# A change to a kernel

A Trainium2 kernel in raw Bass. Each change is traced through the code before it is run; then its result is given, and at the end why.

## The inputs

From the reference program:

~~~python
D_MODEL = 1024
BATCH = 1
SEQ = 256
DEPTH = 1
HEAD_DIM = 64
ROPE_THETA = 10000.0
EPS = 1e-6
NEG_INF = -1e30
DIL_GROUPS = ((128, 1), (512, 4), (2048, 16))
N_DIL_GROUPS = 3
DIL_HEADS_PER_GROUP = 4
DIL_HEADS = N_DIL_GROUPS * DIL_HEADS_PER_GROUP
DIL_WIDTH = DIL_HEADS * HEAD_DIM
DIL_OUT = DIL_HEADS_PER_GROUP * HEAD_DIM
DIFF_HEADS = D_MODEL // (2 * HEAD_DIM)
DIFF_QK_WIDTH = DIFF_HEADS * 2 * HEAD_DIM
DIFF_V_WIDTH = DIFF_HEADS * 2 * HEAD_DIM
DIFF_Q_BLOCK = 128
N_BRANCHES = 2
GATE_WIDTH = N_BRANCHES * D_MODEL
IN_WIDTH = 3 * DIL_WIDTH + 2 * DIFF_QK_WIDTH + DIFF_V_WIDTH + GATE_WIDTH
IN_SPLITS = (DIL_WIDTH, 2 * DIL_WIDTH, 3 * DIL_WIDTH,
             3 * DIL_WIDTH + DIFF_QK_WIDTH,
             3 * DIL_WIDTH + 2 * DIFF_QK_WIDTH,
             3 * DIL_WIDTH + 2 * DIFF_QK_WIDTH + DIFF_V_WIDTH)
PEER_HEADS = 8
PEER_N_KEYS = 128
PEER_N_EXPERTS = PEER_N_KEYS * PEER_N_KEYS
PEER_TOPK = 16
PEER_QUERY_DIM = 256
PEER_CHUNK = 128
CHUNK = 64
def setup_inputs(seed=0):
    out = dict(first_inputs(seed))
    for name, value in second_inputs(seed + 1).items():
        if name != "x":
            out[name + "_2"] = value
    return out
def setup_inputs(seed=0):
    import zlib
    import numpy as np
    out = dict(_drawn_inputs(seed))
    spreads = {}
    factors = {'norm1_g': 4.375,
     'b_gate': 6.56,
     'qn_a': 7.009,
     'kn_a': 8.0,
     'qn_b': 7.135,
     'kn_b': 8.0,
     'lam_q1': 2.89,
     'lam_q2': 8.0,
     'lam_k2': 4.349,
     'subln_g': 4.967,
     'norm2_g': 2.798,
     'hgrn_norm_2': 3.943,
     'xattn_norm_2': 7.337,
     'mem_norm_2': 3.67,
     'b_group_2': 23.988,
     'b_expert_2': 45.721,
     'final_norm_2': 8.021,
     'ffn_norm_2': 7.932}
    for name, (base, spread) in spreads.items():
        noise = np.random.default_rng([zlib.crc32(name.encode()), seed]).standard_normal(out[name].shape)
        drawn = base * np.exp(spread * noise) if base else spread * noise
        out[name] = __import__('jax').numpy.asarray(drawn.astype(out[name].dtype))
    for name, factor in factors.items():
        out[name] = (out[name] * factor).astype(out[name].dtype)
    return out
~~~

## The kernel

This version passes the check below. Parts that the changes do not touch are left out, as marked.

~~~python
import concourse.bass as bass
from concourse import mybir
from contextlib import ExitStack
import math
P = 128
S = 256
TT = S // P
D = 1024
DC = D // P
HD = 64
A_SLOTS, A_GROUPS = 4, 3
A_HEADS = A_SLOTS * A_GROUPS
# ... lines 13 to 30 left out
RH = 4
# ... lines 32 to 34 left out
N_EXP, N_GRP, PER_GRP = 16, 4, 4
FE = 512
UW = 2048
# ... lines 38 to 52 left out
U_WO = U_PB + 4
U_WQ = U_WO + 4
# ... lines 55 to 63 left out
EARLY, KEPT = 18, 6
# ... lines 65 to 67 left out
def at_u(i):
    return U_PEER + i if i < EARLY else U_PEER + 2 * EARLY + max(0, 2 * (i - EARLY) - 1)
# ... lines 70 to 75 left out
def splits(u):
    return u if u < WHOLE_1 else u - WHOLE
SLOTS = P
N_BLK = N_GRP + 1
STEPS = N_BLK * PER_GRP
M_UNITS = 6 * STEPS
RAW_RING, W_RING = 6, 4
def m_in(s):
    return 0 if s == 0 else 6 * s - 2
def m_down(s):
    return m_in(s + 1) + 4 if s + 1 < STEPS else M_UNITS - 2
def is_gate(m):
    return m < M_UNITS - 2 and m % 6 in (4, 5) or m < 2
# ... lines 89 to 96 left out
def hybrid_block_then_mixer_memory_moe_kernel(nc, io):
    f32, f32r = mybir.dt.float32, mybir.dt.float32r
    i32, u32 = mybir.dt.int32, mybir.dt.uint32
    ALU, ACT, AX = mybir.AluOpType, mybir.ActivationFunctionType, mybir.AxisListType
    ctx = ExitStack()
    with ctx:
        def sb(name, shape, dt=f32):
            return ctx.enter_context(nc.sbuf_tensor(name, shape, dt))
        def sem(name):
            return ctx.enter_context(nc.semaphore(name))
        raw = sb("raw", [P, 2, UW])
        whi = sb("whi", [P, 2, UW], f32r)
        with nc.sbuf_tensor("spare", [P, 2, UW], f32) as spare_tensor:
            spare = spare_tensor
        wlo = sb("wlo", [P, 2, UW], f32r)
        X = sb("X", [P, TT, D])
        H = sb("H", [P, TT, D])
        thi = sb("thi", [P, DC, S], f32r)
        tlo = sb("tlo", [P, DC, S], f32r)
        with nc.sbuf_tensor("MOD", [P, 6 * D], f32) as mod_tensor:
            MOD = mod_tensor
        y_parts = sb("y_parts", [P, 2, D], f32r)
        to_tok = sb("to_tok", [P, N_BLK, S], f32r)
        mod_rest = sb("mod_rest", [P, 4 * D - N_BLK * S])
        MID = sb("MID", [P, 7168])
        with nc.sbuf_tensor("h2T", [P, DC, S], f32) as h2T_tensor:
            h2T = h2T_tensor
        phi = sb("phi", [P, 2, 512], f32r)
        plo = sb("plo", [P, 2, 512], f32r)
        ident = sb("ident", [P, P])
        iota = sb("iota", [P, S])
        SM = sb("SM", [P, 280])
# ... lines 129 to 132 left out
        ps = ctx.enter_context(nc.psum_tensor("ps", [P, 8, 512], f32))
# ... lines 134 to 154 left out
        mid = MID[:, :]
        mod = MOD[:, :].rearrange("p (m d) -> p m d", m=6)
        sh1, sc1, g1, sh2, sc2, g2 = (mod[:, m, :] for m in range(6))
# ... lines 158 to 175 left out
        gain = mid[:, 6144:7168]
# ... lines 177 to 197 left out
        shift_rows = mid[:, 4096:4096 + P]
        shift_spread = mid[:, 4224:4224 + D].rearrange("p (c n) -> p c n", c=DC)
# ... lines 200 to 224 left out
        act_s = [mid[:, 4096 + i * 512:4608 + i * 512] for i in range(2)]
# ... lines 226 to 266 left out
        r_cmp = mid[:, 384:384 + TT * 80].rearrange("p (t g a b) -> p t g a b", t=TT, g=5, a=4)
        r_tie = mid[:, 576:576 + TT * 80].rearrange("p (t g a b) -> p t g a b", t=TT, g=5, a=4)
        r_rank = mid[:, 768:808].rearrange("p (t n) -> p t n", t=TT)
        r_sel = mid[:, 832:872].rearrange("p (t n) -> p t n", t=TT)
        r_low = mid[:, 896:912].rearrange("p (a b) -> p a b", a=4)
# ... lines 272 to 278 stand in the diff
        dest = mid[:, 1032:1034]
        over4, over1 = mid[:, 1036:1040], mid[:, 1040:1041]
# ... lines 281 to 286 left out
        before = lup
        ones_m = mid[:, 4224:4352]
# ... lines 289 to 296 left out
        unit_hi, unit_split, unit_used = sem("unit_hi"), sem("unit_split"), sem("unit_used")
        x_loaded, c_loaded, rows_loaded, gain_loaded = (
            sem("x_loaded"), sem("c_loaded"), sem("rows_loaded"), sem("gain_loaded"))
# ... lines 300 to 309 left out
        tile_done, shift_ready = sem("tile_done"), sem("shift_ready")
# ... lines 311 to 325 left out
        gate_shift, gate_exp, routed, route_tr, route_in = (
            sem("gate_shift"), sem("gate_exp"), sem("routed"), sem("route_tr"), sem("route_in"))
        oa_ready, ob_ready, g_full, g_free = sem("oa_ready"), sem("ob_ready"), sem("g_full"), sem("g_free")
        g_spilled, g_loaded = [sem("g_spilled0"), sem("g_spilled1")], sem("g_loaded")
        h2_joined, s_spilled, s_loaded = sem("h2_joined"), [sem("s_spilled0"), sem("s_spilled1")], [sem(f"s_loaded{k}") for k in range(4)]
        gelu_done, w_done, w_hi, w_lo = sem("gelu_done"), sem("w_done"), sem("w_hi"), sem("w_lo")
        z_sig, f_ready, f_log, lev_d, lev_exp, lev_qk, lev_full, lev_free = (
            sem("z_sig"), sem("f_ready"), sem("f_log"), sem("lev_d"), sem("lev_exp"), sem("lev_qk"),
            sem("lev_full"), sem("lev_free"))
        conv_ready, conv_hi, conv_lo, ro_full, ro_sq, ro_ms, ro_std = (
            sem("conv_ready"), sem("conv_hi"), sem("conv_lo"), sem("ro_full"),
            sem("ro_sq"), sem("ro_ms"), sem("ro_std"))
        x_bias, x_norm, xo_full, xo_hi, xo_lo = (
            sem("x_bias"), sem("x_norm"), sem("xo_full"), sem("xo_hi"), sem("xo_lo"))
        hf_tr, hf_even, hf_odd = sem("hf_tr"), sem("hf_even"), sem("hf_odd")
        r_full = sem("r_full")
        grp_ready, grp_counted, over_ready = sem("grp_ready"), sem("grp_counted"), sem("over_ready")
# ... lines 343 to 345 left out
        m_hi, m_lo, m_used = sem("m_hi"), sem("m_lo"), sem("m_used")
# ... lines 347 to 398 left out
        def _(sp):
# ... lines 400 to 406 left out
            sp.dma_start(X[:, :, :], io["x"].rearrange("(t p) d -> p t d", p=P)).then_inc(x_loaded, 16)
            for k in range(2):
                sp.dma_start(raw[:, k, :], stream[DC + k, :, :]).then_inc(raw_loaded[k], 16)
            def stream_units(first, last, whole):
                with sp.Fori(first // 2, last // 2) as i:
                    for k in range(2):
                        sp.wait_ge(unit_split, 2 * i + (k - 1 - whole - DC))
# ... lines 414 to 417 left out
            for u in range(late + 1, U_PA + 3):
                sp.wait_ge(unit_split, u - 1 - DC)
# ... lines 420 to 425 left out
            for u in range(WHOLE_0 + 2, resume):
# ... lines 427 to 430 left out
                if u - 2 in APART:
                    sp.wait_ge(raw_loaded[u % 2], landed(u - 2))
                    sp.wait_ge(unit_used, u - 4 - SPLIT_U + 1)
                elif u - 2 < WHOLE_1:
                    sp.wait_ge(unit_used, u - 2 - SPLIT_U + 1)
                else:
                    sp.wait_ge(unit_split, splits(u - 2) + 1 - DC)
                sp.dma_start(raw[:, u % 2, :], stream[apart.get(u, u), :, :]).then_inc(raw_loaded[u % 2], 16)
            stream_units(resume, U_MOE, WHOLE)
            def load(m, unit):
                if m >= RAW_RING:
                    sp.wait_ge(m_lo, halves_before(m - RAW_RING, 1) + 1)
                elif m >= 4:
                    sp.wait_ge(unit_split, splits(U_MOE) + m - 5 - DC)
# ... lines 445 to 468 left out
        def _(pool):
# ... lines 470 to 473 left out
            nc.gpsimd.memset(ident[:, :], 0.0).then_inc(pool_chain, 1)
# ... lines 475 to 477 left out
            def load_gain(j):
                pool.dma_start(gain, io["gains"][j, :].partition_broadcast(P)).then_inc(gain_loaded, 16)
            load_gain(0)
            pool.wait_ge(unit_used, 2)
# ... lines 482 to 485 left out
            pool.wait_ge(rows_ready, ROWS[T_OB])
            load_gain(1)
# ... lines 488 to 493 stand in the diff
                pool.wait_ge(g_spilled[b], 16 * (S // GC // 2))
            for b in range(2):
# ... lines 496 to 528 left out
        def _(act):
            chain = [0]
            def mark(ins):
                chain[0] += 1
                ins.then_inc(act_chain, 1)
            def settle():
                act.wait_ge(act_chain, chain[0])
            def hi(u, off=0, at=None, at_off=None):
# ... lines 537 to 539 left out
                if s >= 2:
                    act.wait_ge(unit_used, s - 1 + off)
                nc.scalar.activation(whi[:, u % 2, :], raw_of(u), ACT.Copy).then_inc(unit_hi, 1)
            def used(u, off=0):
                act.wait_ge(unit_used, u - SPLIT_U + 1 + off)
# ... lines 545 to 547 left out
            def norm(j, src, ready, counts):
# ... lines 549 to 551 left out
                for t in range(TT):
                    act.wait_ge(ready, counts[t])
# ... lines 554 to 572 left out
            def tr_high(t, first=0, groups=None):
                for k in range(T_GROUPS[t]) if groups is None else groups:
# ... lines 575 to 577 left out
                    nc.scalar.activation(thi[:, chunks, tokens], ps[:, tr_bank(t, k), :].rearrange(
                        "p (c t) -> p c t", t=tokens.stop - tokens.start), ACT.Copy).then_inc(tr_hi, 1)
# ... lines 580 to 670 left out
            def b_copy(h):
                act.wait_ge(heads_tr, h + 1)
                nc.scalar.activation(b_pT[h % 2], ps[:, 4, :], ACT.Copy).then_inc(heads_trT, 1)
# ... lines 674 to 729 left out
            def early_act(i):
# ... lines 731 to 733 left out
                nc.scalar.activation(early_in(i), ps[:, early_bank(i), :], ACT.Gelu).then_inc(gelu_done, 1)
                if i >= KEPT:
                    act.wait_ge(gelu_done, i + 1)
# ... lines 737 to 743 left out
            for q in range(3):
                act.wait_ge(route_tr, q + 1)
                nc.scalar.activation(routeT[:, q, :], ps[:, 4 + q, 0:S], ACT.Copy).then_inc(route_in, 1)
            early_act(FIRST - 1)
            for n in range(S // GT):
                c, k = n // (GC // GT), n % (GC // GT)
                act.wait_ge(g_full, n + 1)
                got = (ps[:, 4 + 2 * (n % 2):6 + 2 * (n % 2), :].rearrange("p a n -> p (a n)")
                       .rearrange("p (t j) -> p j t", j=N_KEYS))
                nc.scalar.activation(G[:, :, n * GT:(n + 1) * GT], got[:, 0:2 * NB, :], ACT.Copy).then_inc(g_free, 1)
                if k == 0 and c >= 2:
                    act.wait_ge(g_spilled[c % 2], 16 * (c // 2))
                nc.scalar.activation(g_stage[c % 2][:, :, k * GT:(k + 1) * GT], got[:, 2 * NB:, :],
                                     ACT.Copy).then_inc(g_free, 1)
# ... lines 758 to 767 left out
            def gated_high(i, off=0, source=None):
                act.wait_ge(w_done, i + 1 + off)
                nc.scalar.activation(phi[:, i % 2, :], act_w[i % 2] if source is None else source, ACT.Copy
                                     ).then_inc(w_hi, 1)
            def expert_act(i, off=0):
                used(at_u(i), 2 * off)
                nc.scalar.activation(act_s[i % 2], ps[:, 4 + i % 2, :], ACT.Gelu).then_inc(gelu_done, 1)
                gated_high(i, off)
            for i in range(EARLY):
                if i >= 2:
                    hi(at_v(i))
                gated_high(i, 0, early_out(i))
            hi(at_u(EARLY))
            hi(at_u(EARLY + 1))
            hi(at_v(EARLY))
            expert_act(EARLY)
            hi(at_u(EARLY + 2))
# ... lines 785 to 815 left out
            nc.scalar.activation(conv_phi, conv_y, ACT.Copy).then_inc(conv_hi, 1)
# ... lines 817 to 872 left out
            def x_copy(h):
                act.wait_ge(heads_tr, B_HEADS + h + 1)
                nc.scalar.activation(x_pT[h].rearrange("p k t -> p (k t)"), ps[:, 4 + h, :], ACT.Copy).then_inc(heads_trT, 1)
            def x_out(h):
                act.wait_ge(xo_full, h + 1)
                nc.scalar.activation(thi[:, 2 * h:2 * h + 2, :].rearrange("p c t -> p (c t)"),
                                     ps[:, 4 + h, :], ACT.Copy).then_inc(xo_hi, 1)
            hi(U_XQ + 2)
            x_query(0)
            hi(U_XQ + 3)
            x_query(1)
            x_exp(0)
# ... lines 885 to 900 left out
                hi(u + 2)
            def m_high(m):
                act.wait_ge(m_loaded[m % RAW_RING], 16 * (m // RAW_RING + 1))
                if m >= W_RING:
                    old = m - W_RING
                    act.wait_ge(m_used, 2 * (old - old % 2 + 2 if old < 4 or is_gate(old) else old + 1))
                else:
                    act.wait_ge(unit_used, U_XO + (2 if m < 2 else 4) - SPLIT_U)
                nc.scalar.activation(m_whi[m % W_RING], m_raw[m % RAW_RING], ACT.Copy).then_inc(m_hi, 2)
            def gate_high(m):
                for x in range(2):
                    half = slice(x * D, (x + 1) * D)
                    for k in (m, m + 1):
                        if k < W_RING:
                            act.wait_ge(unit_used, U_XO + 2 - SPLIT_U)
                        else:
                            act.wait_ge(m_used, 2 * (m - W_RING) + 2 * (x + 1))
                        if x == 0:
                            act.wait_ge(m_loaded[k % RAW_RING], 16 * (k // RAW_RING + 1))
                        nc.scalar.activation(m_whi[k % W_RING][:, half], m_raw[k % RAW_RING][:, half], ACT.Copy
                                             ).then_inc(m_hi, 1)
# ... lines 922 to 927 left out
            for k in (0, 2):
                act.wait_ge(hf_tr, k + 1)
                nc.scalar.activation(hT[:, 4 * (k % 2):4 * (k % 2) + 4, k // 2 * P:(k // 2 + 1) * P],
                                     ps[:, 4 + k, :].rearrange("p (c t) -> p c t", c=4), ACT.Copy).then_inc(hf_even, 1)
# ... lines 932 to 935 left out
            def gathered_high(b):
                for q in range(2):
                    act.wait_ge(rows_moved, 2 * b + q + 1)
                    nc.scalar.activation(thi[:, 4 * q:4 * q + 4, b % 2 * P:(b % 2 + 1) * P],
                                         ps[:, 5 + q, :].rearrange("p (c t) -> p c t", c=4), ACT.Copy).then_inc(rows_hi, 1)
            def hidden_high(s):
                act.wait_ge(hid_tr, s + 1)
                nc.scalar.activation(phi[:, s % 2, :], ps[:, 2, :], ACT.Copy).then_inc(hid_hi, 1)
            def rows_out(b):
                act.wait_ge(m_used, 2 * (m_down(PER_GRP * (b + 1) - 1) + 2))
                for h in range(2):
                    nc.scalar.activation(y_hi[:, h * 512:(h + 1) * 512], ps[:, 3 + h, :], ACT.Copy).then_inc(y_copied, 1)
            gathered_high(0)
            for s in range(STEPS):
                b, a = s // PER_GRP, s % PER_GRP
                if s:
                    m_high(m_in(s) + 2)
                    m_high(m_in(s) + 3)
# ... lines 954 to 959 stand in the diff
                    m_high(m_down(s - 1))
# ... lines 961 to 971 stand in the diff
                for h in range(2):
                    half_square(6, t, h, X, y_added, 4 * (N_BLK - 1) + 2 * t + h + 1)
        @block.vector
        def _(dve):
            chain = [0]
            def mark(ins):
                chain[0] += 1
                ins.then_inc(dve_chain, 1)
            def settle():
                dve.wait_ge(dve_chain, chain[0])
            def lo(u, off=0):
                dve.wait_ge(unit_hi, splits(u) - SPLIT_U + 1 + off)
                nc.vector.tensor_tensor(wlo[:, u % 2, :], raw_of(u), whi[:, u % 2, :].bitcast(f32),
                                        ALU.subtract).then_inc(unit_split, 1)
            def used(u, off=0):
                dve.wait_ge(unit_used, u - SPLIT_U + 1 + off)
# ... lines 988 to 999 left out
            def half_rows(j, t, src, out_sem):
                dve.wait_ge(norm_std, TT * j + t + 1)
                mark(nc.vector.reciprocal(rstd[:, t:t + 1], std[:, t:t + 1]))
                dve.wait_ge(gain_loaded, 16 * (j + 1))
                settle()
                for h in range(2):
                    nc.vector.scalar_tensor_tensor(H[:, t, half_cols(h)], src[:, t, half_cols(h)], rstd[:, t:t + 1],
                                                   gain[:, half_cols(h)], ALU.mult, ALU.mult).then_inc(out_sem, 1)
            def norm(j, src, out_sem):
                for t in range(TT):
# ... lines 1010 to 1014 left out
                    dve.wait_ge(gain_loaded, 16 * (j + 1))
# ... lines 1016 to 1030 left out
            nc.vector.tensor_copy(silu_cols, siluc.unsqueeze(2).broadcast_to([P, DC, P])).then_inc(ones_ready, 1)
            def ada_sum(u):
# ... lines 1033 to 1035 left out
                if c:
                    dve.wait_ge(unit_split, at - DC)
# ... lines 1038 to 1041 left out
                last.then_inc(unit_split, 1)
# ... lines 1043 to 1273 left out
            def b_maxima(h):
                b = h % 2
                dve.wait_ge(heads_scored, h + 1)
                mark(nc.vector.tensor_reduce(b_max[:, 4 * b:4 * b + 4],
                                             ps[:, 2 * b:2 * b + 2, :].rearrange("p m (t n) -> p (m t) n", t=TT),
                                             axis=AX.X, op=ALU.max))
# ... lines 1280 to 1350 left out
            dve.wait_ge(gate_ready, TT)
            for n in range(4):
# ... lines 1353 to 1358 stand in the diff
                    ada_out((10, 11), 6, ada_full, 3)
                else:
                    tr_low(T_MIXED, groups=(0, 1))
                    lo(U_WO)
                for t in range(TT):
                    group(N_PB + 2 * b + t, U_PB + 2 * b + 1, t, b, proj[:, t, GL0 + D + b * 512:GL0 + D + (b + 1) * 512],
# ... lines 1365 to 1377 stand in the diff
                    group(N_WO + 2 * b + t, U_WO + 2 * b + 1, t, b, g1[:, b * 512:(b + 1) * 512], X, False,
                          x_ready, None, 2 if b == 1 else None)
# ... lines 1380 to 1383 left out
            for t in range(TT):
                dve.wait_ge(x_ready, 2 + t + 1)
                half_rows(1, t, X, rows_ready)
            tr_low(T_H2)
            lo(U_WQ + 1)
# ... lines 1389 to 1408 left out
            for t in range(TT):
# ... lines 1410 to 1468 left out
                nc.vector.tensor_tensor(route[:, t, 2, :].rearrange("p (h k) -> p h k", h=PH), gate_e,
                                        gate_r.unsqueeze(2).broadcast_to([P, PH, TOPK]), ALU.mult).then_inc(routed, 1)
            dve.wait_ge(routed, TT)
            dve.wait_ge(route_in, 3)
            for n in range(S // GT):
# ... lines 1474 to 1476 left out
                nc.vector.tensor_tensor(one_a[k], iota[:, 0:P].unsqueeze(1).broadcast_to([P, GT, P]),
                                        routeT[:, 0, n * GT:(n + 1) * GT].unsqueeze(2).broadcast_to([P, GT, P]),
                                        ALU.is_equal).then_inc(oa_ready, 1)
# ... lines 1480 to 1486 left out
            def weighted(i, off=0, place=None, buffers=None):
                place = 2 * (i if place is None else place)
                gelu, out = buffers or (act_s[i % 2], act_w[i % 2])
                dve.wait_ge(gelu_done, i + 1 + off)
                nc.vector.tensor_tensor(out.rearrange("p (j t) -> p j t", j=2), gelu.rearrange("p (j t) -> p j t", j=2),
                                        G[:, bass.ds(place + 2 * off, 2), :], ALU.mult).then_inc(w_done, 1)
            def weighted_low(i, off=0, source=None):
                out = act_w[i % 2] if source is None else source
                dve.wait_ge(w_hi, i + 1 + off)
                nc.vector.tensor_tensor(plo[:, i % 2, :], out, phi[:, i % 2, :].bitcast(f32),
                                        ALU.subtract).then_inc(w_lo, 1)
            def gated(i, off=0, place=None):
                weighted(i, off, place)
                weighted_low(i, off)
            for i in range(EARLY):
                if i >= KEPT:
                    dve.wait_ge(s_loaded[(i - KEPT) % 4], 16 * ((i - KEPT) // 4 + 1))
                weighted(i, buffers=(early_out(i), early_out(i)))
                if i:
                    lo(at_v(i))
                weighted_low(i, source=early_out(i))
            lo(at_u(EARLY))
            lo(at_u(EARLY + 1))
            lo(at_v(EARLY))
            gated(EARLY)
            lo(at_u(EARLY + 2))
            gated(EARLY + 1)
            lo(at_v(EARLY + 1))
            for first, count, place in ((EARLY + 2, NB - EARLY - 2, EARLY + 2), (NB, NP - NB, 0)):
                if first == NB:
                    dve.wait_ge(g_loaded, 32 * NB)
                with dve.Fori(0, count // 2) as r:
                    for k in range(2):
                        i = first + k
                        lo(at_u(i + 1), 4 * r)
                        gated(i, 2 * r, place + k)
                        lo(at_v(i), 4 * r)
            dve.wait_ge(tile_done, 3)
            dve.wait_ge(ada_free, 8)
            for n in range(4):
                t, cols = n // 2, half_cols(n % 2)
                if n == 2:
                    used(U_MIX - 1)
                mark(nc.vector.tensor_tensor(mid[:, n * 512:(n + 1) * 512], ps[:, n, :], g2[:, cols], ALU.mult))
                settle()
                nc.vector.tensor_tensor(X[:, t, cols], X[:, t, cols], mid[:, n * 512:(n + 1) * 512], ALU.add
# ... lines 1533 to 1647 left out
            def collect(l):
# ... lines 1649 to 1657 left out
                for t in range(TT):
                    got = ps[:, bank + t, :].rearrange("p (h n) -> p h n", h=RH)
# ... lines 1660 to 1734 left out
            def x_low(h):
                dve.wait_ge(xo_hi, h + 1)
                nc.vector.tensor_tensor(tlo[:, 2 * h:2 * h + 2, :],
                                        ps[:, 4 + h, :].rearrange("p (c t) -> p c t", c=2),
                                        thi[:, 2 * h:2 * h + 2, :].bitcast(f32), ALU.subtract).then_inc(xo_lo, 1)
# ... lines 1740 to 1760 left out
            def gate_low(m, x):
                half = slice(x * D, (x + 1) * D)
                for k in (m, m + 1):
                    dve.wait_ge(m_hi, halves_before(k, x) + 1)
# ... lines 1765 to 1770 stand in the diff
            for k in (1, 3):
                dve.wait_ge(hf_tr, k + 1)
                nc.vector.tensor_copy(hT[:, 4 * (k % 2):4 * (k % 2) + 4, k // 2 * P:(k // 2 + 1) * P],
                                      ps[:, 4 + k, :].rearrange("p (c t) -> p c t", c=4)).then_inc(hf_odd, 1)
            for a in range(4):
                mark(nc.vector.tensor_scalar(r_low[:, a, :], iota[:, 0:4], float(a), None, ALU.is_lt))
            gate_low(0, 0)
# ... lines 1778 to 1780 left out
                mark(nc.vector.tensor_tensor(r_log[:, t, :], ps[:, t, 0:20], r_bias, ALU.add))
            settle()
# ... lines 1783 to 1792 stand in the diff
            mark(nc.vector.reciprocal(r_sum, r_sum))
# ... lines 1794 to 1814 stand in the diff
                                                ALU.is_lt, ALU.mult))
            dve.wait_ge(grp_counted, 1)
            cum = ps[:, 7, 0:TT * N_GRP].rearrange("p (t g) -> p t g", t=TT)
            count = ps[:, 7, TT * N_GRP:(TT + 1) * N_GRP]
            dve.wait_ge(grp_ready, 1)
            mark(nc.vector.tensor_tensor(d_all, cum, g_first.unsqueeze(1).broadcast_to([P, TT, N_GRP]), ALU.add))
            mark(nc.vector.scalar_tensor_tensor(d_over, cum, float(SLOTS), g_over.unsqueeze(1).broadcast_to([P, TT, N_GRP]),
                                                ALU.is_ge, ALU.mult))
            mark(nc.vector.scalar_tensor_tensor(over4, count, float(SLOTS), iota[:, 0:N_GRP], ALU.is_gt, ALU.mult))
# ... lines 1824 to 1830 left out
            def slots_of(b):
                for t in range(TT):
                    nc.vector.tensor_scalar(to_slot[:, b, t, :], iota[:, 0:P], dest[:, t:t + 1], -float(SLOTS * b),
                                            ALU.subtract, ALU.is_equal).then_inc(slots_ready, 1)
            slots_of(0)
            for t in range(TT):
                nc.vector.tensor_scalar(diag[:, t, :], ident[:, :], dest[:, t:t + 1], None, ALU.mult).then_inc(diag_ready, 1)
# ... lines 1838 to 1852 left out
            def gathered_low(b):
                for q in range(2):
                    dve.wait_ge(rows_hi, 2 * b + q + 1)
                    at = slice(b % 2 * P, (b % 2 + 1) * P)
                    nc.vector.tensor_tensor(tlo[:, 4 * q:4 * q + 4, at], ps[:, 5 + q, :].rearrange("p (c t) -> p c t", c=4),
                                            thi[:, 4 * q:4 * q + 4, at].bitcast(f32), ALU.subtract).then_inc(rows_lo, 1)
                dve.wait_ge(slot_w_moved, b + 1)
                mark(nc.vector.tensor_copy(slot_w[b % 2], ps[:, 7, 16:20]))
            def hidden(s):
                b, a = s // PER_GRP, s % PER_GRP
                dve.wait_ge(m_silu, s + 1)
                dve.wait_ge(m_used, 2 * (m_in(s) + 4))
# ... lines 1865 to 1868 left out
            def hidden_low(s):
                dve.wait_ge(hid_hi, s + 1)
                nc.vector.tensor_tensor(plo[:, s % 2, :], ps[:, 2, :], phi[:, s % 2, :].bitcast(f32),
                                        ALU.subtract).then_inc(hid_lo, 1)
# ... lines 1873 to 1878 left out
            def add_rows(b, t):
                for h in range(2):
                    cols = slice(h * 512, (h + 1) * 512)
                    dve.wait_ge(y_back, 4 * b + 2 * t + h + 1)
                    nc.vector.tensor_tensor(X[:, t, cols], X[:, t, cols], ps[:, 5 + h, :], ALU.add).then_inc(y_added, 1)
# ... lines 1884 to 1897 left out
            for b in range(N_BLK):
                nc.vector.tensor_scalar(to_tok[:, b, :], dest_T, float(SLOTS * b), None, ALU.is_equal
                                        ).then_inc(toks_ready, 1)
            for s in range(STEPS):
                b, a = s // PER_GRP, s % PER_GRP
                if s:
                    m_low(m_in(s) + 2)
                    m_low(m_in(s) + 3)
                    if a == 1 and b:
                        rows_low(b - 1)
                    hidden_low(s - 1)
                    if a == 2 and b:
# ... lines 1910 to 1927 stand in the diff
            for t in range(TT):
                half_mean(6, t)
            for t in range(TT):
                dve.wait_ge(y_added, 4 * (N_BLK - 1) + 2 * t + 2)
                half_rows(6, t, X, out_ready)
        @block.tensor
        def _(pe):
# ... lines 1935 to 1938 left out
            def arrived(u, off=0):
                pe.wait_ge(unit_split, splits(u) + 1 + off - DC)
            def free_bank(n, off=0):
                if n >= 4:
                    pe.wait_ge(acc_free, n - 3 + off)
# ... lines 1944 to 1978 left out
            def rows_part(n, u, k, t, off=0, uoff=0, at=None, source=rows_of, stage=None, ends=False):
# ... lines 1980 to 1992 left out
                if t == TT - 1:
                    last.then_inc(unit_used, 1)
# ... lines 1995 to 2000 left out
            def block_T(out, u, uoff=0, stage=None):
                arrived(u, uoff)
                s = u % 2
                for fb in range(2):
                    for c in range(DC):
                        if stage is not None and c % 2 == 0:
                            pe.wait_ge(tr_lo, chunk_groups(stage, c))
                        cols = slice(c * 256 + fb * P, c * 256 + (fb + 1) * P)
                        last = mm3(out[:, fb * S:(fb + 1) * S], whi[:, s, cols], wlo[:, s, cols],
                                   thi[:, c, :], tlo[:, c, :], c == 0, c == DC - 1)
                last.then_inc(unit_used, 1)
# ... lines 2012 to 2017 left out
            def whole_T(out, u, quarters=range(4)):
                if 0 in quarters:
                    pe.wait_ge(raw_loaded[u % 2], landed(u))
                for q in quarters:
                    fb = q // 2
# ... lines 2023 to 2201 left out
            last.then_inc(unit_used, 1)
# ... lines 2203 to 2218 left out
            pe.wait_ge(shift_ready, 1)
# ... lines 2220 to 2232 left out
            for h in range(PH):
                if h == 2:
                    pe.wait_ge(h2_joined, 1)
                group_T(n_query(h), U_WQ + h, T_H2 if h == 0 else None)
                if h:
                    head_scores(h - 1)
            head_scores(PH - 1)
            u0 = U_PEER
            def scores_of(i, u, off=0, uoff=0):
                if i >= 2:
                    pe.wait_ge(gelu_done, i - 1 + off)
                block_T(ps[:, 4 + i % 2, :], u, uoff)
            for i in range(FIRST - 1):
                if i >= 2 and early_bank(i) == early_bank(i - 2):
                    pe.wait_ge(gelu_done, i - 1)
                whole_T(ps[:, early_bank(i), :], at_u(i))
            whole_T(ps[:, early_bank(FIRST - 1), :], at_u(FIRST - 1), (0, 1))
            pe.wait_ge(gelu_done, FIRST - 2)
            pe.wait_ge(routed, TT)
            for q in range(3):
                for t in range(TT):
                    last = nc.tensor.transpose(ps[:, 4 + q, t * P:(t + 1) * P], route[:, t, q, :], ident[:, :])
                last.then_inc(route_tr, 1)
            whole_T(ps[:, early_bank(FIRST - 1), :], at_u(FIRST - 1), (2, 3))
            pe.wait_ge(route_in, 3)
            for n in range(S // GT):
# ... lines 2259 to 2269 left out
                if n % 4 == 0:
                    pe.wait_ge(gelu_done, i - 1)
                whole_T(ps[:, early_bank(i), :], at_u(i), (n % 4,))
            pe.wait_ge(gelu_done, EARLY)
            pe.wait_ge(g_free, 2 * S // GT)
            def values_of(i, u, off=0, uoff=0):
                arrived(u, uoff)
                pe.wait_ge(w_lo, i + 1 + off)
# ... lines 2278 to 2286 left out
                last.then_inc(unit_used, 1)
# ... lines 2288 to 2389 left out
            for k in range(4):
                t = k // 2
                pe.wait_ge(rows_ready, ROWS[T_HF] - 2 * TT + k + 1)
                for n in range(4):
                    c = 4 * (k % 2) + n
                    last = nc.tensor.transpose(ps[:, 4 + k, n * P:(n + 1) * P], H[:, t, c * P:(c + 1) * P], ident[:, :])
# ... lines 2396 to 2398 left out
            for t in range(TT):
                pe.wait_ge(hf_even, t + 1)
                pe.wait_ge(hf_odd, t + 1)
                for c in range(DC):
                    last = nc.tensor.matmul(ps[:, t, 0:20], hT[:, c, t * P:(t + 1) * P], wr[:, c, :],
# ... lines 2404 to 2416 stand in the diff
                if b >= 2:
                    pe.wait_ge(y_added, 4 * (b - 1))
# ... lines 2419 to 2436 left out
            def gate_up(s, bank):
# ... lines 2438 to 2441 left out
                for c in range(DC):
# ... lines 2443 to 2447 left out
                    if c % 4 == 3:
                        last.then_inc(m_used, 2)
# ... lines 2450 to 2456 left out
            def down(s):
# ... lines 2458 to 2461 left out
                for k in range(2):
# ... lines 2463 to 2471 left out
                    last.then_inc(m_used, 2)
# ... lines 2473 to 2567 left out
~~~

## The check

Each version is built for the chip and then run in the instruction-level simulator with its race detector on. The run must end, and the outputs must be finite and agree with the reference within bounds. A version can fail by a data race, a semaphore race, a deadlock, NaN or inf, wrong values, a read of memory that it has not written, or a refusal by the build. The simulator fills memory that was never written with NaN and refuses most reads of bytes that still belong to an earlier tile. The race detector takes semaphore waits and drains, with what follows from them, as order. Queue order serves between TensorE's matmuls and transposes, except in the row-tile case below; on another engine it does not order a compute instruction's write after an earlier compute instruction's read, whatever the distance. It also counts as data races, when nothing orders them, two engines on one PSUM bank and 32-partition quadrant, reads included; two matmuls from different row tiles of one tiling mode into one bank and quadrant; and two Pool instructions in which different Q7 cores both read or both write the same 16 partitions, the cores being counted from each operand's start partition. A wait on an engine's compute instruction covers its earlier compute instructions. Most reads of SBUF or PSUM bytes last written under another tensor's name are refused, padding included.

## Change 1, to the kernel above

~~~diff
--- before.py
+++ after.py
@@ -272,7 +272,8 @@
         r_sum = mid[:, 912:912 + TT * 5]
         e_sum = mid[:, 928:936].rearrange("p (t g) -> p t g", t=TT)
         comb = mid[:, 960:960 + TT * N_EXP].rearrange("p (t g a) -> p t g a", t=TT, g=N_GRP)
-        in_grp = mid[:, 1000:1008].rearrange("p (t g) -> p t g", t=TT)
+        grp_pad = mid[:, 1576:1596]
+        in_grp = grp_pad[:, 8:16].rearrange("p (t g) -> p t g", t=TT)
         g_first, g_over = mid[:, 1008:1012], mid[:, 1012:1016]
         d_over = mid[:, 1016:1024].rearrange("p (t g) -> p t g", t=TT)
         d_all = mid[:, 1024:1032].rearrange("p (t g) -> p t g", t=TT)
@@ -488,6 +489,7 @@
             pool.wait_ge(rows_ready, ROWS[T_MIXED])
             pool.dma_start(keysT, io["keysT"].rearrange("p (b n) -> p b n", b=NHH)).then_inc(keys_loaded, 16)
             pool.wait_ge(tr_lo, T_BASE[T_H2 + 1])
+            pool.wait_ge(unit_split, splits(U_WQ + 1) + 1 - DC)
             nc.gpsimd.tensor_tensor(h2T[:, :, :], thi[:, :, :].bitcast(f32), tlo[:, :, :].bitcast(f32), ALU.add
                                     ).then_inc(h2_joined, 1)
             for b in range(2):
@@ -954,6 +956,8 @@
                     if a == 1 and b:
                         rows_out(b - 1)
                     hidden_high(s - 1)
+                if s == 0:
+                    gate_high(m_in(1))
                 act.wait_ge(m_used, 2 * (m_in(s) + 2))
                 nc.scalar.activation(silu_g[s % 2], ps[:, 0, :], ACT.Silu).then_inc(m_silu, 1)
                 if s:
@@ -961,11 +965,11 @@
                     m_high(m_down(s - 1) + 1)
                 if a == 2 and b + 1 < N_BLK:
                     gathered_high(b + 1)
-                if s + 1 < STEPS:
+                if s and s + 1 < STEPS:
                     gate_high(m_in(s + 1))
-            hidden_high(STEPS - 1)
             m_high(m_down(STEPS - 1))
             m_high(m_down(STEPS - 1) + 1)
+            hidden_high(STEPS - 1)
             rows_out(N_BLK - 1)
             root_table()
             for t in range(TT):
@@ -1353,6 +1357,13 @@
                 t, h = n // 2, n % 2
                 group(N_PA + n, U_PA, t, h, proj[:, t, GL0 + h * 512:GL0 + (h + 1) * 512], mixed, True, None)
             tr_low(T_OB)
+            dve.wait_ge(gain_loaded, 16 * 2)
+            mark(nc.vector.tensor_tensor(gain, gain, sc2, ALU.mult))
+            mark(nc.vector.tensor_tensor(shift_spread, sh2.rearrange("p (c n) -> p c n", c=DC),
+                                         ident[:, 0:DC].unsqueeze(2).broadcast_to([P, DC, P]), ALU.mult))
+            settle()
+            nc.vector.tensor_reduce(shift_rows, shift_spread.rearrange("p c n -> p n c"), axis=AX.X, op=ALU.add
+                                    ).then_inc(shift_ready, 1)
             for b in range(2):
                 if b == 0:
                     lo(U_PB + 2)
@@ -1365,13 +1376,6 @@
                           mixed, False, rows_ready, H, 1 if b == 1 else None)
                 lo(U_PB + 2 * b + 3)
             tr_low(T_MIXED, groups=(2, 3))
-            dve.wait_ge(gain_loaded, 16 * 2)
-            mark(nc.vector.tensor_tensor(gain, gain, sc2, ALU.mult))
-            mark(nc.vector.tensor_tensor(shift_spread, sh2.rearrange("p (c n) -> p c n", c=DC),
-                                         ident[:, 0:DC].unsqueeze(2).broadcast_to([P, DC, P]), ALU.mult))
-            settle()
-            nc.vector.tensor_reduce(shift_rows, shift_spread.rearrange("p c n -> p n c"), axis=AX.X, op=ALU.add
-                                    ).then_inc(shift_ready, 1)
             for b in range(2):
                 lo(U_WO + 2 * b + 2)
                 for t in range(TT):
@@ -1765,6 +1769,7 @@
                     nc.vector.tensor_tensor(m_wlo[k % W_RING][:, half], m_raw[k % RAW_RING][:, half],
                                             m_whi[k % W_RING][:, half].bitcast(f32), ALU.subtract).then_inc(m_lo, 1)
             mark(nc.vector.memset(ones_m, 1.0))
+            mark(nc.vector.memset(grp_pad, 0.0))
             mark(nc.vector.tensor_scalar(g_first, iota[:, 0:N_GRP], float(SLOTS), None, ALU.mult))
             mark(nc.vector.tensor_scalar(g_over, iota[:, 0:N_GRP], -float(SLOTS), float((N_GRP - 1) * SLOTS),
                                          ALU.mult, ALU.add))
@@ -1783,10 +1788,24 @@
             NG5 = N_GRP + 1
             lv = r_log.rearrange("p t (g a) -> p (t g) a", a=4)
             pv5 = r_prob.rearrange("p t (g a) -> p (t g) a", a=4)
+            cmp3 = r_cmp.rearrange("p t g a b -> p (t g) a b")
+            tie3 = r_tie.rearrange("p t g a b -> p (t g) a b")
+            own = lv.unsqueeze(3).broadcast_to([P, TT * NG5, 4, 4])
+            other = lv.unsqueeze(2).broadcast_to([P, TT * NG5, 4, 4])
+            mark(nc.vector.tensor_tensor(tie3, other, own, ALU.is_equal))
+            mark(nc.vector.tensor_tensor(cmp3, other, own, ALU.is_gt))
             mark(nc.vector.tensor_reduce(r_sum, lv, axis=AX.X, op=ALU.max))
             settle()
+            mark(nc.vector.tensor_tensor(tie3, tie3, r_low.unsqueeze(1).broadcast_to([P, TT * NG5, 4, 4]), ALU.mult))
             nc.vector.tensor_tensor(lv, lv, r_sum.unsqueeze(2).broadcast_to([P, TT * NG5, 4]),
                                     ALU.subtract).then_inc(small_logs, 1)
+            settle()
+            mark(nc.vector.tensor_tensor(cmp3, cmp3, tie3, ALU.add))
+            settle()
+            rank = r_rank.rearrange("p t (g a) -> p (t g) a", a=4)
+            mark(nc.vector.tensor_reduce(rank, cmp3, axis=AX.X, op=ALU.add))
+            settle()
+            nc.vector.tensor_scalar(in_grp, r_rank[:, :, 0:4], 0.5, None, ALU.is_lt).then_inc(grp_ready, 1)
             dve.wait_ge(small_exps, 3)
             mark(nc.vector.tensor_reduce(r_sum, pv5, axis=AX.X, op=ALU.add))
             settle()
@@ -1794,21 +1813,6 @@
             settle()
             mark(nc.vector.tensor_tensor(pv5, pv5, r_sum.unsqueeze(2).broadcast_to([P, TT * NG5, 4]), ALU.mult))
             settle()
-            cmp3 = r_cmp.rearrange("p t g a b -> p (t g) a b")
-            tie3 = r_tie.rearrange("p t g a b -> p (t g) a b")
-            own = pv5.unsqueeze(3).broadcast_to([P, TT * NG5, 4, 4])
-            other = pv5.unsqueeze(2).broadcast_to([P, TT * NG5, 4, 4])
-            mark(nc.vector.tensor_tensor(cmp3, other, own, ALU.is_gt))
-            mark(nc.vector.tensor_tensor(tie3, other, own, ALU.is_equal))
-            settle()
-            mark(nc.vector.tensor_tensor(tie3, tie3, r_low.unsqueeze(1).broadcast_to([P, TT * NG5, 4, 4]), ALU.mult))
-            settle()
-            mark(nc.vector.tensor_tensor(cmp3, cmp3, tie3, ALU.add))
-            settle()
-            rank = r_rank.rearrange("p t (g a) -> p (t g) a", a=4)
-            mark(nc.vector.tensor_reduce(rank, cmp3, axis=AX.X, op=ALU.add))
-            settle()
-            nc.vector.tensor_scalar(in_grp, r_rank[:, :, 0:4], 0.5, None, ALU.is_lt).then_inc(grp_ready, 1)
             mark(nc.vector.scalar_tensor_tensor(r_sel[:, :, 0:4], r_rank[:, :, 0:4], 0.5, r_prob[:, :, 0:4],
                                                 ALU.is_lt, ALU.mult))
             mark(nc.vector.scalar_tensor_tensor(r_sel[:, :, 4:20], r_rank[:, :, 4:20], 1.5, r_prob[:, :, 4:20],
@@ -1910,18 +1914,21 @@
                         add_rows(b - 1, 1)
                     m_low(m_down(s - 1))
                     m_low(m_down(s - 1) + 1)
+                else:
+                    gate_low(m_in(1), 0)
+                    gate_low(m_in(1), 1)
                 hidden(s)
                 if a == 2 and b + 1 < N_BLK:
                     gathered_low(b + 1)
-                if s + 1 < STEPS:
+                if s and s + 1 < STEPS:
                     gate_low(m_in(s + 1), 0)
                 if a == 1 and b:
                     add_rows(b - 1, 0)
-                if s + 1 < STEPS:
+                if s and s + 1 < STEPS:
                     gate_low(m_in(s + 1), 1)
-            hidden_low(STEPS - 1)
             m_low(m_down(STEPS - 1))
             m_low(m_down(STEPS - 1) + 1)
+            hidden_low(STEPS - 1)
             rows_low(N_BLK - 1)
             add_rows(N_BLK - 1, 0)
             add_rows(N_BLK - 1, 1)
@@ -2404,13 +2411,10 @@
                                             start=c == 0, stop=c == DC - 1)
             last.then_inc(r_full, 1)
             pe.wait_ge(grp_ready, 1)
-            for k in range(TT + 1):
-                out = ps[:, 7, k * N_GRP:(k + 1) * N_GRP]
-                earlier = range(min(k, TT))
-                for t in earlier:
-                    last = nc.tensor.matmul(out, ones_m, in_grp[:, t, :], start=t == 0, stop=k == TT and t == TT - 1)
-                if k < TT:
-                    last = nc.tensor.matmul(out, before, in_grp[:, k, :], start=k == 0, stop=True)
+            counts = ps[:, 7, 0:(TT + 1) * N_GRP]
+            nc.tensor.matmul(counts, before, grp_pad[:, 8:20], start=True, stop=False)
+            nc.tensor.matmul(counts, ones_m, grp_pad[:, 4:16], start=False, stop=False)
+            last = nc.tensor.matmul(counts, ones_m, grp_pad[:, 0:12], start=False, stop=True)
             last.then_inc(grp_counted, 1)
             def gather(b):
                 pe.wait_ge(slots_ready, TT if b == 0 else TT * (b + 1) + 1)
~~~

### Trace

1. Hunks in diff order.
- `grp_pad = mid[:, 1576:1596]` is added; `in_grp` becomes its columns 8:16, which are mid 1584:1592.
- Pool gains a wait on `unit_split` before the `h2T` add.
- ACT: `gate_high(m_in(1))` moves ahead of the first `Silu`. The last `hidden_high` moves behind two `m_high`.
- DVE: the `gain`/`shift_spread`/`shift_rows` block moves ahead of the PB loop (mid 4096:5248 and 6144:7168, `shift_ready`).
- DVE: a memset of `grp_pad` is added.
- DVE: the ranking is taken from `lv` instead of `pv5`, before `small_exps` (`grp_ready`, `r_cmp`, `r_tie`, `r_rank`).
- DVE: `gate_low(4, ·)` moves ahead of `hidden(0)`; the last `hidden_low` moves behind two `m_low`.
- PE: five count matmuls become three on bank 7, columns 0:12.

2. Pool wait. Can it close a cycle? PE asks for `h2_joined` only at `h == 2`. Heads 0 and 1 use `U_WQ` and `U_WQ + 1`. The awaited value `splits(U_WQ + 1) + 1 - DC` is the one that `arrived(U_WQ + 1)` takes. DVE reaches `lo(U_WQ + 1)` right after `tr_low(T_H2)`, with nothing from Pool printed between them. Of `unit_used`, ACT's high copy for that unit needs only older values. Head 1's weights therefore arrive without `h2_joined`, and no cycle appears.

3. Shift block, semaphores. Pool issues `load_gain(1)` after `rows_ready` reaches `ROWS[T_OB]`. Those rows are what `tr_low(T_OB)` splits, so `gain_loaded >= 32` does not depend on later DVE work. The printed Pool waits ahead of the load concern T_OB or earlier. PE's `shift_ready >= 1` is met sooner, and there is still one increment.

4. Shift block, sources. Is MOD complete for `sh2` and `sc2`? They are slices m = 3 and m = 4, columns 3072:5120, which are 512-column pieces 6 to 9. The `ada_out` that now follows the block names pieces `(10, 11)`, columns 5120:6144, which is `g2`. The calls for pieces 4 to 9 are left out. Nothing printed shows the needed slices produced late.

5. Shift block, destinations. `shift_rows` must live through the WO groups, as it did before, so scratch shared by both uses of `group` cannot cover it there. New is the overlap in time with the PB groups, which read `proj` and `mixed`. The definitions of both are left out. `gain`, at 6144:7168, was already being loaded during these groups, so only 4096:5248 is newly live. No printed line puts a live PB operand there; this stays the least visible access.
Inside the block, `settle()` stands between the spread multiply and the reduce, which the Trainium skill requires for a Vector read after write. The later `half_rows(1, ...)` finds `gain` already multiplied, and still has its own `settle()`.

6. `grp_pad` bytes. The range 1576:1596 is clear of every printed router view, among them `r_cmp` 384:544, `r_tie` 576:736, `r_rank` 768:808, `comb` 960:992, `dest` 1032:1034, `over1` 1040. It is also clear of `ones_m` 4224:4352. Some views in lines 281 to 286 are left out. All columns 0:20 are set by the memset under MID's name; `in_grp` then rewrites 8:16 after several settles. PE's `grp_ready` wait is on the `in_grp` write and covers the earlier memset.

7. Ranking hazards. `r_log` writes are marked and settled before the block. `tie3`, `cmp3` and the max all read `lv`, each marked, then `settle()`. Only then does the in-place subtract write `lv`, so its reads are done. The same settle orders the `tie3` rewrite, and `r_low` was marked before the `r_log` settle. The next settle covers the `tie3` multiply, then come `cmp3` add, settle, reduce, settle, `in_grp`. The subtract increments `small_logs` alone, and no new step reads `lv` afterwards.
`r_sum` is overwritten only after `small_exps`, whose exponentials follow `small_logs`. The removed block leaves `pv5` multiply, `settle()`, then `r_sel`, so `r_prob` is current and `r_rank` long settled.

8. Ranking values. Does order by logit equal order by probability? In exact arithmetic Exp and a positive scale preserve order; rounding or underflow can make ties. Strongly negative experts may underflow to equal zeros and formerly went to the lower index; their weight is zero either way. A top-group tie would need logits within rounding. The tie array compares equality and is masked by `r_low`, so the lower index still wins. No systematic difference follows.

9. Counts. Let A and B be the four-column `in_grp` of t = 0 and t = 1; the pad is [0, 0, A, B, 0].
- `before` on 8:20 gives [LA, LB, 0].
- `ones_m` on 4:16 gives [0, 1A, 1B].
- `ones_m` on 0:12 gives [0, 0, 1A].
The sum is [LA, 1A + LB, 1A + 1B], what the five matmuls computed. The first has start, which by the Trainium skill's PSUM page clears the bank's bits and overwrites all 12 columns; the other two accumulate. Bank 7's earlier reader is the `hf_odd` copy with k = 3, and PE waited for `hf_odd` 2. DVE reads the counts after `grp_counted`. PE could now start before `small_exps`; `before = lup` is older data, its producer left out, and no printed exponential writes it.

10. First gate move. m_in(1) = 4. For x = 0, units 4 and 5 need `m_used >= 2`; for x = 1, `>= 4`. The first Silu needs `2 * (0 + 2) = 4`. Gate s = 0 gives +2 at c = 3 and +2 at c = 7, so both are met before the up half. `hidden(0)` needs 8, from units 2 and 3, whose copies precede this loop. DVE's `gate_low(4, ·)` needs ACT's new early copies, which do not need `hidden(0)`. Loads 4 and 5 wait only on `unit_split`. The order of `m_hi` and `m_lo` increments is unchanged: 4 and 5, then 6 and 7.

11. Middle and last trips. At s = 1 the guard `if s and ...` keeps `gate_high(10)` and `gate_low(10, ·)` in place. At s = 19, m_in = 112 and m_down = 118. `m_high(118)` needs `2 * 115 = 230` and `m_high(119)` needs 232. Unit 115 belongs to the up half of step 19, which `hidden(19)` also awaits with `2 * 116 = 232`, so neither needs the final hidden transpose. Loads 118 and 119 reuse the raw slots of 112 and 113, split during step 18. ACT runs both `m_high`, then `hidden_high(19)`; DVE mirrors this, so the `m_hi`, `m_lo`, `hid_hi` chain has no loop.

12. Weighing. Semaphore orders, count algebra and in-place writes all close. The riskiest new access is the early write of mid 4096:5248 beside the PB groups, with `grp_pad`'s place second. For the first, the closest printed support is that `gain` and `shift_rows` already outlived group calls; the views of `proj` and `mixed` are not printed. With no printed conflict, the forecast is a pass with that reservation.

Verdict before the run: it passes the check (chance of passing: 77 in 100).

### Result

The version failed with a data race.

~~~text
RaceCondition: Single-core race (core 0)
WRITE(whi) without proper synchronization with prior op READ(whi) which is PE instruction #8893, but this WRITE is only synchronized with PE instructions through #8890.
Prior Instruction I-11458 :  PE Matmult out=[dt.float32@ps_set+512:[[4096, 128], [1, 512]]] in=[dt.float32r@whi_set+1024:[[4096, 128], [2048, 2], [1, 256]], dt.float32r@tlo_set+1024:[[2048, 128], [1, 128]]] start_tensor_calc=False stop_tensor_calc=False tile_size=(128, 128) tile_position=(0, 0) 
Current Instruction I-2472 : ACT Activation out=[dt.float32r@whi_set:[[4096, 128], [1, 2048]]] in=[dt.float32@raw_set:[[4096, 128], [1, 2048]], 0, 1, 0] func=ActivationFunctionType.Copy  update:S[m_hi]+=2
~~~

## Trying a fix

ACT is about to write a whole `whi` slot, with `m_hi` += 2, so the line is in `m_high`. PE instruction #8893 still reads that slot from column 1024, over two slots with step 2048; the write is ordered only through #8890. `m_high(118)` replaces unit 114, for which the formula gives `2 * (old + 1)` = 230. Units 114 and 115 are the up pair of step 19, read together: `gate_up` raises `m_used` to 230 after c = 3 and to 232 after c = 7, so chunks 4 to 7 remain. The change set this off by moving `hidden_high(STEPS - 1)`, whose `hid_tr` wait covered them, behind `m_high`. The repair must supply 232 for unit 118; elsewhere replaced up pairs are guarded by `old < 4` or `gate_high`. `m_low` likely follows through `m_hi`. The moved order stays.

~~~diff
--- before.py
+++ after.py
@@ -906,5 +906,5 @@
                 if m >= W_RING:
                     old = m - W_RING
-                    act.wait_ge(m_used, 2 * (old - old % 2 + 2 if old < 4 or is_gate(old) else old + 1))
+                    act.wait_ge(m_used, 2 * (old - old % 2 + 2 if old < 4 or is_gate(old) or m >= M_UNITS - 2 else old + 1))
                 else:
                     act.wait_ge(unit_used, U_XO + (2 if m < 2 else 4) - SPLIT_U)
~~~

Unit 118 now waits for 232, reached by the last up matmul of step 19, as unit 119 already does. That matmul needs units 114 and 115, whose copies ACT and DVE finish earlier, and neither of units 118 and 119, so no cycle arises. All other counts are unchanged. The fault lay near the end of the run, so most other moves were already exercised; the remaining risk is a fault in the tail or a wrong value, which weighs little. Chance of passing: 90 in 100.

The patched version passed the check.

The run confirms that a wait for 232 closes the race and that the remaining tail is clean; the patched version was not run on a chip. The patch cures the fault. It gives up only the overlap of unit 118's copy with chunks 4 to 7 of the last up half. Restoring `hidden_high(STEPS - 1)` ahead of `m_high` would likely serve too, but takes back that move. That `hid_tr` covered these reads rests on left-out PE lines.

## Why change 1 failed

The deciding rule comes from the code's count: a copy over a whole slot whose old contents are read as half of a pair may start only after the pair's last chunk, so unless a wait still ahead of it covers those reads, the wait must be for `2 * (old - old % 2 + 2)`, not `2 * (old + 1)`. `gate_high` may wait for less on its first half, because it rewrites the slots by halves. Before the change the `hidden_high(STEPS - 1)` ahead of the copy likely supplied the difference. A chip could be harmed (not run): the Trainium skill's architecture page says that engines run in parallel and synchronize only through semaphores, so ACT may replace weights that PE has yet to stream.

The trace in hindsight. Step 11 went wrong. It computed "`m_high(118)` needs `2 * 115 = 230`" correctly, but asked only whether the wait could be met, never whether 230 frees the slot. Step 10 had already written the needed fact for the gate half, +2 at c = 3 and +2 at c = 7; applied to the up half, 230 is only the halfway point.

The printed code hinted at the pairing: `gate_high` treats `(m, m + 1)` by halves, and `m_high` uses `old - old % 2 + 2` for gate units and for `old < 4`, but `old + 1` for others. Earlier `m_high(m_down(s - 1))` calls replace gate units, so only the last step's down copy meets an up unit.

The old order likely supplied the missing wait: `hidden_high(19)` follows the hidden transpose, which likely needs `hidden(19)`, and that waits for `2 * (m_in(19) + 4)` = 232. Step 12 repeated the error: it said that the semaphore orders all close, and put the main risk in mid 4096:5248 and `grp_pad`, while the patched version passes with both of those moves in place.

To carry over. When a change moves a ring-slot overwrite ahead of another wait, check that its own semaphore count, or a wait still ahead of it, covers the last read of the old contents, especially at the final trip where the slot's previous occupant is of a different kind.
